# A change to a kernel

A Trainium2 kernel in raw Bass. Each change is traced through the code before it is run; then its result is given, and at the end why.

## The inputs

From the reference program:

~~~python
D_MODEL = 1024
BATCH = 1
SEQ = 512
DEPTH = 2
EXPAND = 2
E_WIDTH = EXPAND * D_MODEL
CONV_W = 3
CHUNK = 128
SG_HEADS = 8
SG_HEAD_DIM = E_WIDTH // SG_HEADS
N_MIXERS = 2
N_A = (DEPTH + 1) // 2
N_B = DEPTH // 2
EPS = 1e-6
kernel_name = "hybrid_shortconv_gmlp_adaln_encoder"
_drawn_inputs = setup_inputs
def setup_inputs(seed: int = 0) -> dict:
    key = jax.random.key(seed)
    ks = jax.random.split(key, 16)
    f32 = jnp.float32
    D, E = D_MODEL, E_WIDTH
    x = jax.random.normal(ks[0], (BATCH, SEQ, D), f32)
    c = jax.random.normal(ks[1], (BATCH, D), f32)
    norm_g = 1.0 + 0.05 * jax.random.normal(ks[2], (DEPTH, D), f32)
    w_mod = 0.2 * D ** -0.5 * jax.random.normal(ks[3], (DEPTH, D, 3 * D), f32)
    b_mod = 0.02 * jax.random.normal(ks[4], (DEPTH, 3 * D), f32)
    a_w_in = D ** -0.5 * jax.random.normal(ks[5], (N_A, D, 4 * E), f32)
    a_w_conv = CONV_W ** -0.5 * jax.random.normal(ks[6], (N_A, E, CONV_W), f32)
    a_w_out = E ** -0.5 * jax.random.normal(ks[7], (N_A, E, D), f32)
    b_w_in = D ** -0.5 * jax.random.normal(ks[8], (N_B, D, 3 * E), f32)
    b_ln_g = 1.0 + 0.05 * jax.random.normal(ks[9], (N_B, E), f32)
    b_ln_b = 0.02 * jax.random.normal(ks[10], (N_B, E), f32)
    b_w_s = CHUNK ** -0.5 * jax.random.normal(ks[11], (N_B, SG_HEADS, CHUNK, CHUNK), f32)
    b_b_s = 1.0 + 0.1 * jax.random.normal(ks[12], (N_B, SG_HEADS, CHUNK), f32)
    b_w_out = E ** -0.5 * jax.random.normal(ks[13], (N_B, E, D), f32)
    final_g = 1.0 + 0.05 * jax.random.normal(ks[14], (D,), f32)
    return {"x": x, "c": c, "norm_g": norm_g, "w_mod": w_mod, "b_mod": b_mod,
            "a_w_in": a_w_in, "a_w_conv": a_w_conv, "a_w_out": a_w_out,
            "b_w_in": b_w_in, "b_ln_g": b_ln_g, "b_ln_b": b_ln_b,
            "b_w_s": b_w_s, "b_b_s": b_b_s, "b_w_out": b_w_out,
            "final_g": final_g}
def setup_inputs(seed=0):
    import zlib
    import numpy as np
    out = dict(_drawn_inputs(seed))
    spreads = {}
    factors = {'norm_g': 5.288, 'b_mod': 3.064, 'b_ln_g': 45.952, 'b_ln_b': 189.746, 'b_b_s': 23.921}
    for name, (base, spread) in spreads.items():
        noise = np.random.default_rng([zlib.crc32(name.encode()), seed]).standard_normal(out[name].shape)
        drawn = base * np.exp(spread * noise) if base else spread * noise
        out[name] = __import__('jax').numpy.asarray(drawn.astype(out[name].dtype))
    for name, factor in factors.items():
        out[name] = (out[name] * factor).astype(out[name].dtype)
    return out
~~~

## The kernel

This version passes the check below. Parts that the changes do not touch are left out, as marked.

~~~python
from contextlib import ExitStack
import numpy as np
import concourse.bass as bass
from concourse import mybir
F32 = mybir.dt.float32
F32R = mybir.dt.float32r
ACT = mybir.ActivationFunctionType
ALU = mybir.AluOpType
P = 128
D = 1024
S = 512
E = 2048
# ... lines 13 to 15 left out
HALF = S // 2
# ... lines 17 to 30 left out
PAIRS = KE // 2
DPAIRS = KD // 2
W_AOUT = 8
W_BV = W_AOUT + 4 * DPAIRS
W_BUZ = W_BV + 16
W_BOUT = W_BUZ
W_END = W_BOUT + 4 * DPAIRS
# ... lines 38 to 42 left out
S_AT = [[q for q, what in enumerate(START_ORDER) if what == f"s{kp}"] for kp in range(4)]
# ... lines 44 to 49 left out
WIDE = 120
WIDE_AT = 32
# ... lines 52 to 56 left out
for _g, _names in enumerate(ORDER):
# ... lines 58 to 64 left out
for _g, _names in enumerate(ORDER_B):
    for _name in _names.split():
        NTH_B[0 if _name == "Q3" and (0, "Q3") not in NTH_B else _g, _name] = len(NTH_B) + 1
N_W = 3584
LOOP_MODS = {1: 10, 2: 12, 3: 14, 4: 16, 5: 18, 6: 8, 7: 9}
# ... lines 70 to 76 stand in the diff
        return Q_RING + 2 * (group - 8) + half
    return Q_START + 12 * ((group - 8) // 2 - 1) + 2 * (group % 2) + half
def late_mods(stage):
    return [m for part in (AOUT_MODS, BOUT_MODS)[stage] for m in part]
# ... lines 81 to 88 left out
def build(nc, stream, xt, cols_d, wst_d, bs_d, out):
    ctx = ExitStack()
    with ctx:
        def sb(name, shape, dt=F32):
            return ctx.enter_context(nc.sbuf_tensor(name, shape, dt))
        def sem(name):
            return ctx.enter_context(nc.semaphore(name))
        base = (nc.sbuf_base + 31) // 32 * 32
        sb("arena", [P, 204 * 256])
# ... lines 98 to 117 left out
        acc_a = at_kb("acc_a", 56, [P, 4, HALF])
        acc_b = at_kb("acc_b", 198, [P, 6, HALF])
# ... lines 120 to 140 left out
        tmp = at_kb("tmp", 176, [P, 4, S])
        work = at_kb("work", 184, [P, 2, S])
        ssum = at_kb("ssum", 196, [P, S])
        cols = sb("cols", [P, N_COL])
        silu_c = sb("silu_c", [P, KD])
        mod = sb("mod", [P, 6 * KD])
        amp = sb("amp", [P, 2 * KD])
        variance = sb("variance", [P, NCH])
        rstd = sb("rstd", [P, NCH])
        ln_rstd = sb("ln_rstd", [P, NCH])
        bstat = sb("bstat", [P, NCH, 4, 6])
# ... lines 152 to 158 stand in the diff
        pp = [ctx.enter_context(nc.psum_tensor(f"pp{b}", [P, S], F32)) for b in range(4)]
        p_aux = ctx.enter_context(nc.psum_tensor("p_aux", [P, 4, S], F32))
        p_small, p_rstd = p_aux[:, 0, :], p_aux[:, 1, :]
        p_pair = [p_aux[:, 2 + u, :] for u in range(2)]
# ... lines 163 to 173 left out
        consts = sem("consts")
        sc_ready = sem("sc_ready")
        acc_used = sem("acc_used")
# ... lines 177 to 183 left out
        stat_sum, var_ready, power_ready = sem("stat_sum"), sem("var_ready"), sem("power_ready")
# ... lines 185 to 195 left out
        z_done_b, y_made_b, x_out, x_back = sem("z_done_b"), sem("y_made_b"), sem("x_out"), [sem(f"x_back{k}") for k in range(4)]
# ... lines 197 to 204 left out
        neg, lo_begun = sem("neg"), sem("lo_begun")
        b11_hi, b11_cut, b2_in = sem("b11_hi"), sem("b11_cut"), [sem(f"b2_in{par}") for par in range(2)]
        t_sum, t_hi_cut, t_cut = sem("t_sum"), sem("t_hi_cut"), sem("t_cut")
        prod, copied, c_sum = sem("prod"), sem("copied"), sem("c_sum")
# ... lines 209 to 214 stand in the diff
            n = CUT_ORDER.index(w)
            return n % RING, 16 * (n // RING + 1)
        def low_made(w):
            n = CUT_ORDER.index(w)
# ... lines 219 to 223 left out
        def small(kp):
            if kp < 2:
                return [p_small[:, WIDE_AT + WIDE * t:WIDE_AT + WIDE * t + 1] for t in range(4)]
            return [p_small[:, 4 * kp + t:4 * kp + t + 1] for t in range(4)]
        def small_pair(kp, first):
            if kp < 2:
                return p_small[:, WIDE_AT:WIDE_AT + 4 * WIDE].rearrange("p (t e) -> p t e", e=WIDE)[:, first:first + 2, 0]
            return p_small[:, 4 * kp + first:4 * kp + first + 2]
# ... lines 232 to 249 left out
        def staged(layer, k, at):
            return tmp[:, k % 4, at] if layer else hf[:, k, at]
# ... lines 252 to 260 left out
        def _(sp):
            for k in range(4):
                sp.dma_start(x_s[:, 2 * k:2 * k + 2, :], xt[:, 2 * k:2 * k + 2, :]).then_inc(x_in[k], 16)
            for q, what in enumerate(START_ORDER[:Q_RING]):
# ... lines 265 to 275 left out
                else:
                    n = CUT_ORDER.index(what)
# ... lines 278 to 288 left out
            def load_mod(i, half):
                if i > 1 or half:
                    sp.wait_ge(m_used, 2 * i + half - 2)
# ... lines 292 to 311 left out
            def load_late_mod(stage, n):
                mods = late_mods(stage)
                if n < len(mods):
                    k = n + stage * len(late_mods(0))
                    if k >= 4:
                        sp.wait_ge(m_used, N_LOOP_MODS + k - 3)
# ... lines 318 to 338 left out
            for j in range(DPAIRS):
                for s in range(4):
                    if j or s:
                        load_late(W_AOUT + 4 * j + s + AHEAD + 4)
                    for _ in range(len(AOUT_MODS[j][2 * s:2 * s + 2])):
# ... lines 344 to 366 left out
            for g in range(2):
                pair_used_b(PAIRS - 1, g)
                for half in range(2):
                    load_late(W_BOUT + 2 * g + half, known=True)
# ... lines 371 to 395 left out
            for n in range(KD):
                half, k = n // DPAIRS, 2 * (n % DPAIRS)
# ... lines 398 to 402 left out
        def _(pool):
            pool.memset(ident[:, :], 0.0).then_inc(consts, 1)
            pool.memset(ones[:, :], 1.0).then_inc(consts, 1)
            pool.wait_ge(consts, 2)
            pool.affine_select(out=ident[:, :], in_=ident[:, :], compare_op=ALU.not_equal, fill=1.0, base=0,
# ... lines 408 to 413 stand in the diff
                pool.dma_start(wl_b[g][:, B_2:B_11].bitcast(F32), raw[:, 2 * g + 1, :],
                               accum_op=ALU.add).then_inc(b2_in_b[g], 16)
            for k in range(N_RSQRT):
                if k == 3:
# ... lines 418 to 421 left out
                if k == 0:
                    for n, w in enumerate(BY_DMA):
                        slot = w_at(w)[0]
                        pool.wait_ge(neg_w, n + 1)
                        pool.dma_start(w_lo_s[:, w % 4, :].bitcast(F32), raw[:, slot, :],
                                       accum_op=ALU.add).then_inc(w_lo_in[slot], 16)
                    with pool.Fori(1, PAIRS) as i:
                        for g in range(4):
# ... lines 430 to 432 left out
                            pool.dma_start(wl[par][:, B_2:B_11].bitcast(F32), raw[:, 2 * par + 1, :],
                                           accum_op=ALU.add).then_inc(b2_in[par], 16)
                    pool.wait_ge(y_made, PAIRS)
                if k == 3:
                    with pool.Fori(0, PAIRS - 1) as i:
# ... lines 438 to 445 left out
        def _(act):
# ... lines 447 to 450 left out
            def cut_hi(w, slot, land, first=False, to=w_hi):
# ... lines 452 to 454 left out
                act.activation(to[:, slot[0], :], raw[:, slot[1], :], ACT.Copy).then_inc(hi_cut, 1)
            def cut_hi_start(w):
                slot, land = w_at(w)
                cut_hi(w, (w % 4, slot), land, first=w <= AHEAD, to=w_hi_s)
                if w in BY_DMA:
                    act.activation(w_lo_s[:, w % 4, :], raw[:, slot, :], ACT.Copy, scale=-1.0).then_inc(neg_w, 1)
# ... lines 461 to 464 left out
            def h_tiles(layer, done, tiles, at):
                for k in tiles:
                    act.wait_ge(h_scaled, done + k + 1)
# ... lines 468 to 475 left out
                    act.wait_ge(h_made, done + k + 1)
                    act.activation(h_hi[:, k, at], staged(layer, k, at), ACT.Copy).then_inc(h_hi_cut, 1)
# ... lines 478 to 483 left out
            for kp, before, after in ((0, [0], [2]), (1, [1], []), (2, [3, 5], [4, 6]), (3, [7], [])):
                if kp == 0:
                    act.wait_ge(consts, 3)
                    act.wait_ge(power_ready, 1)
                    act.wait_ge(sq_added, SQ_START)
                    for st in range(2):
                        ins = act.activation(work[:, 0, P * st:P * (st + 1)], ident[:, :], ACT.Copy,
# ... lines 491 to 504 left out
            def cut_b11(i, g, first=False):
# ... lines 506 to 511 left out
                act.activation(hi, b11, ACT.Copy).then_inc(b11_hi, 1)
# ... lines 513 to 518 left out
            def neg_b2(i, g):
                par = g % 2
                act.activation(wl[par][:, B_2:B_11], raw[:, 2 * par + 1, :], ACT.Copy, scale=-1.0).then_inc(neg, 1)
            def hi_t(i, g, n, first=False):
# ... lines 523 to 526 left out
                act.activation(wh[g % 2][:, at], wt[g % 2][:, at], ACT.Copy).then_inc(t_hi_cut, 1)
            def copy_p(i, g, n, early=False):
# ... lines 529 to 531 left out
                act.activation(pc[:, g % 2, (0, 2, 1)[n], :], bank_a[g % 2][:, 0:HALF], ACT.Copy).then_inc(copied, 1)
            def hi_s(n):
                act.wait_ge(s_sum, (1, 2, 4, 3)[n])
                act.activation(s_hi[:, n, :, :], s_f[:, n, :, :], ACT.Copy).then_inc(s_hi_cut, 1)
            def conv_centre(i, u):
                act.wait_ge(conv_in, i)
                if u == 0:
                    act.wait_ge(y_made, i)
# ... lines 540 to 546 left out
            for u in range(2):
                act.wait_ge(blocks, FREE + 9)
                act.activation(tmp[:, 2 + u, :], pp[u][:, :], ACT.Copy).then_inc(cg_ready, 1)
# ... lines 550 to 554 left out
            for u in range(2):
                act.wait_ge(xh_used, u + 1)
                act.activation(work[:, u, :], tmp[:, 2 + u, :], ACT.Copy,
                               scale=cols[:, C_CONV + KE + u:C_CONV + KE + u + 1]).then_inc(conv_first, 1)
            hi_s(2)
            for u in range(2):
                act.wait_ge(blocks, FREE + 10 + u + 1)
                act.activation(tmp[:, u, :], p_pair[u][:, :], ACT.Silu).then_inc(sz_ready, 1)
# ... lines 563 to 604 left out
            def cut_hi_first(w):
                act.wait_ge(landed[w % 4], 16 * (w // 4 + 15))
                act.wait_ge(prod, made(PAIRS - 1, 2, "Q3"))
                act.activation(w_hi[:, w % 4, :], raw[:, w % 4, :], ACT.Copy).then_inc(hi_cut, 1)
            def y_high(n, name):
                act.wait_ge(prod, made(PAIRS - 1, 3, name))
                act.wait_ge(y_made, n + 1)
                act.activation(y_hi[:, 2 * n:2 * n + 2, :], y32[:, 2 * n:2 * n + 2, :], ACT.Copy).then_inc(y_hi_cut, 1)
            beside_first()
            with act.Fori(1, PAIRS - 1) as i:
# ... lines 615 to 631 left out
            y_high(2, "Q7")
            y_high(3, "Q3")
            cut_hi_first(W_AOUT + 2)
            for n in range(4, PAIRS):
# ... lines 636 to 641 stand in the diff
                    act.wait_ge(sq_added, 2 * j + (SQ_START + SQ_STEPS * layer + 1))
                    act.activation(tmp[:, 2 + u, :], x_of[layer][:, bass.ds(2 * j + u, 1), :] if not isinstance(j, int)
                                   else x_of[layer][:, 2 * j + u, :], ACT.Square).then_inc(sq_ready, 1)
            def square_half(layer, half):
                for u in range(2):
                    act.wait_ge(x_updated, X_STEPS * layer + FREE + 1 + 6 + 2 * half + u + 1)
                    if half == 1:
                        act.wait_ge(stat_sum, 2 * layer + 2)
                    act.activation(work[:, 1, HALF * u:HALF * (u + 1)], x_of[layer][:, 6 + u, halves[half]],
                                   ACT.Square).then_inc(sq_ready, 1)
# ... lines 652 to 657 stand in the diff
                act.activation(rs_bc[:, n * S:(n + 1) * S], p_pair[n][:, :], ACT.Copy).then_inc(sv_used, 1)
            last = W_AOUT // 4 + DPAIRS - 1
            cut_hi_late(last, 0)
            square_half(0, 0)
# ... lines 662 to 684 left out
            def hi_s_b(n):
                act.wait_ge(s_sum_b, (1, 2, 4, 3)[n])
                act.activation(s_hi[:, n, :, :], s_f[:, n, :, :], ACT.Copy).then_inc(s_hi_cut_b, 1)
            def free_b(i, g, name):
                if not isinstance(i, int) or i:
                    act.wait_ge(prod_b, made_b(i - 1, g, name))
                elif g:
# ... lines 692 to 694 left out
            def cut_b11_b(i, g):
# ... lines 696 to 698 left out
                act.activation(wh_b[g][:, B_11:N_W].rearrange("p (k e) -> p k e", e=P), r[:, :, 0, :],
                               ACT.Copy).then_inc(b11_hi_b, 1)
            def hi_b2_b(i, g):
                act.wait_ge(landed[2 * g + 1], landed_b(i))
                free_b(i, g, "Q3")
                act.activation(wh_b[g][:, B_2:B_11], raw[:, 2 * g + 1, :], ACT.Copy)
            def neg_b2_b(g):
                act.activation(wl_b[g][:, B_2:B_11], raw[:, 2 * g + 1, :], ACT.Copy, scale=-1.0).then_inc(neg_b, 1)
            def hi_t_b(i, g, n):
# ... lines 708 to 710 left out
                act.activation(wh_b[g][:, at], wt_b[g][:, at], ACT.Copy).then_inc(t_hi_cut_b, 1)
            def copy_p_b(i, g, n):
                act.wait_ge(prod_b, made_b(i, g, ("Q1", "Q6", "Q7")[n]))
                act.wait_ge(c_sum_b, of_b(i, g, 3, OFF - 3))
                act.activation(pc_b[:, g, (0, 2, 1)[n], :], bank_a_b[g][:, 0:HALF], ACT.Copy).then_inc(copied_b, 1)
            def gelu_u(i):
                for u in range(2):
                    act.wait_ge(c_sum_b, of_b(i, 0, 3, OFF + 2 + u))
                    act.activation(tmp[:, 2 + u, :], tmp[:, 2 + u, :], ACT.Gelu, scale=(1.0, -1.0)[u]).then_inc(u_done, 1)
            def silu_z_b(i):
                for u in range(2):
                    act.wait_ge(c_sum_b, of_b(i, 1, 3, OFF + 2 + u))
                    act.activation(tmp[:, u, :], tmp[:, u, :], ACT.Silu, scale=(1.0, -1.0)[u]).then_inc(z_done_b, 1)
# ... lines 724 to 762 left out
            with act.Fori(1, PAIRS - 1) as i:
# ... lines 764 to 767 left out
            def cut_hi_first_b(w):
                act.wait_ge(landed[w % 4], 16 * (w // 4 + 15 + UZ_SLOTS // 4))
                act.wait_ge(prod_b, made_b(PAIRS - 1, 1, "Q5"))
                act.activation(w_hi_b[:, w % 4, :], raw[:, w % 4, :], ACT.Copy).then_inc(hi_cut, 1)
            def y_high_b(n, name):
                act.wait_ge(prod_b, made_b(PAIRS - 1, 1, name))
                act.wait_ge(y_made_b, n + 1)
                act.activation(y_hi[:, 2 * n:2 * n + 2, :], y32[:, 2 * n:2 * n + 2, :], ACT.Copy).then_inc(y_hi_cut, 1)
# ... lines 776 to 783 left out
            y_high_b(2, "Q7")
            y_high_b(3, "Q3")
            cut_hi_first_b(W_BOUT + 2)
            y_high_b(4, "Q3")
            y_high_b(5, "Q3")
# ... lines 789 to 797 stand in the diff
            square_half(1, 1)
        @block.tensor
        def _(pe):
            for s in free_at_start["pe"]:
                pe.sem_inc(s, FREE)
            def unit(out, stationary, rhs_hi, rhs_lo, kts, first, last, beside=None):
                for n, kt in enumerate(kts):
                    hi, lo = stationary(n)
                    if beside is not None:
# ... lines 807 to 809 left out
                    mm = pe.matmul(out, lo, rhs_hi(kt), start=False, stop=last and n == len(kts) - 1)
                return mm
            def weights(ring, u, of=None):
                return lambda n: tuple(a[:, ring, 256 * n + P * u:256 * n + P * (u + 1)]
                                       for a in (of or (w_hi, w_lo)))
            def rows(a, at=ALL):
                return lambda kt: a[:, kt, at]
            def keep_clock(n):
# ... lines 818 to 834 stand in the diff
                for st in range(2):
                    pe.matmul(p_half[half][:, st:st + 1], ssum[:, HALF * half + P * st:HALF * half + P * (st + 1)],
                              ones[:, 0:1], start=st == 0, stop=False, skip_group_check=True)
                pe.wait_ge(sq_ready, KD + SQUARES * layer + 6 + 2 * half + 2)
                for st in range(2):
                    mm = pe.matmul(p_half[half][:, st:st + 1], work[:, 1, HALF + P * st:HALF + P * (st + 1)],
                                   ones[:, 0:1], start=False, stop=True, skip_group_check=True)
                mm.then_inc(stat_sum, 1)
            def broadcast(out, n, at):
                pe.wait_ge(diag_ready, n)
                pe.matmul(out, ones[:, :], work[:, 0, at], start=True, stop=True).then_inc(rstd_bc, 1)
            def start_columns(kp):
                pe.wait_ge(s_used, 4 * (kp + 1) - sum(S_DIRECT[:kp + 1]))
                for t in range(4):
                    mm = pe.matmul(small(kp)[t], acc_s[:, kp % 2, P * t:P * (t + 1)], ones[:, 0:1],
                                   start=not S_DIRECT[kp], stop=True, skip_group_check=S_DIRECT[kp] > 0)
                mm.then_inc(acc_used, 1)
            def direct_columns(kp, j):
                slot, land = s_at(kp, j)
                pe.wait_ge(ms_in[slot], land)
                for n in range(2):
                    for t in range(4):
                        mm = pe.matmul(p_small[:, WIDE_AT + WIDE * t:WIDE_AT + WIDE * (t + 1)],
                                       raw_s[:, slot, S * n + P * t:S * n + P * (t + 1)], silu_w[:, 2 * j + n, :],
                                       start=j == 0 and n == 0 and t == 0, stop=False, skip_group_check=True)
                mm.then_inc(direct_done, 1)
            pe.wait_ge(consts, 3)
# ... lines 862 to 865 left out
            for st in range(NCH):
                mm = pe.matmul(p_rstd[:, st:st + 1], ssum[:, P * st:P * (st + 1)], ones[:, 0:1], start=True, stop=True)
            mm.then_inc(stat_sum, 1)
# ... lines 869 to 875 left out
            for kp in range(4):
                w = (0, 1, 3, 4)[kp]
                pe.wait_ge(hi_cut, CUT_ORDER.index(w) + 1)
# ... lines 879 to 882 left out
                for n in range(2):
                    k = 2 * kp + n
                    pe.wait_ge(h_hi_cut, k + 1)
                    for s in (w_hi_s, w_lo_s):
                        if n == 0 and s is w_lo_s:
                            pe.wait_ge(*low_made(w))
                        for b in range(2):
                            for u in range(2):
                                part(b, u, n, s, h_hi, s is w_hi_s and k == 0, False)
                    pe.wait_ge(h_cut, k + 1)
                    for b in range(2):
                        for u in range(2):
                            mm = part(b, u, n, w_hi_s, h_lo, False, k == KD - 1)
                        if n == 1:
                            mm.then_inc(blocks, 1)
# ... lines 898 to 901 left out
                for u in range(2):
                    for n in range(2):
                        k = 2 * kp + n
                        at = slice(256 * (k % 4) + P * u, 256 * (k % 4) + P * (u + 1))
                        mm = unit(p_pair[u][:, :], lambda _: (w_hi_s[:, w % 4, at], w_lo_s[:, w % 4, at]),
                                  rows(h_hi), rows(h_lo), (k,), k == 0, k == KD - 1)
                    if kp % 2:
                        mm.then_inc(blocks, 1)
# ... lines 910 to 918 left out
            def product(out, at, width, par, hi_of, lo_of, fresh, layer=0):
                for k in range(4):
# ... lines 921 to 923 left out
                    mm = pe.matmul(out, lo, hi_of(k), start=False, stop=k == 3, skip_group_check=not fresh)
                mm.then_inc((prod, prod_b)[layer], 1)
# ... lines 926 to 935 left out
            def q5(i, g):
# ... lines 937 to 939 left out
                if g % 2:
                    pe.wait_ge(y_made, 1)
# ... lines 942 to 951 left out
            def q2(i, g):
                pe.wait_ge(b2_in[g % 2], of_slot(i, g, 0))
                pe.wait_ge(c_sum, of_pair(i, g, 3, OFF - 4))
                if g % 2:
                    pe.wait_ge(y_made, 1)
# ... lines 957 to 963 left out
            with pe.Fori(1, PAIRS) as i:
# ... lines 965 to 990 left out
            def out_product(layer, w0, j):
                for s in range(4):
                    out_slot(layer, w0, j, s)
                    for u in range(2):
# ... lines 995 to 1001 stand in the diff
            def last_out_product(layer, w0):
                for half in range(2):
                    for s in range(4):
                        out_slot(layer, w0, DPAIRS - 1, s)
                        for u in range(2):
                            if s == 0 and half == 1:
                                pe.wait_ge(x_updated, X_STEPS * layer + FREE + 6 + u)
                            mm = unit(pp[last_bank(layer, half) + u][:, 0:HALF], weights(s, u, out_ring[layer]), rows(y_hi, halves[half]),
                                      rows(y_lo, halves[half]), range(4 * s, 4 * s + 4), s == 0, s == 3)
                            if half == 1:
                                mm.then_inc(blocks, 1)
                            elif s == 3:
                                mm.then_inc(half_done, 1)
# ... lines 1015 to 1018 left out
            for j in range(DPAIRS - 1):
# ... lines 1020 to 1024 left out
            for n in range(2):
                mm = pe.matmul(p_pair[n].rearrange("q (h p) -> q h p", p=P), ones[:, :], ws[:, 4 * n:4 * n + 4, :],
                               start=True, stop=True)
            mm.then_inc(rs_summed, 1)
# ... lines 1029 to 1037 left out
            for half in range(2):
# ... lines 1039 to 1042 left out
                for s in range(4):
                    pe.wait_ge(consumed, W_BV + s + Q_MINUS_W + 1)
                    for n in range(2):
                        pe.wait_ge(h_cut, KD * (1 + half) + 2 * s + n + 1)
                        for st in (2 * half, 2 * half + 1):
                            mm = v_tile(st, s, n)
                            if half == 1 and n == 1:
                                mm.then_inc(blocks, 1)
# ... lines 1051 to 1055 left out
                if half == 0:
                    mm.then_inc(half_done, 2)
            with pe.Fori(1, 4) as c:
                for s in range(4):
                    pe.wait_ge(consumed, 4 * c + (W_BV + s + Q_MINUS_W + 1))
                    for st in range(NCH):
                        if s == 0:
                            pe.wait_ge(v_gelu, 4 * c + (st - 3))
                        for n in range(2):
                            mm = v_tile(st, s, n)
                        if st % 2:
                            mm.then_inc(blocks, 1)
# ... lines 1068 to 1092 left out
            def mix(i):
                pe.wait_ge(sv_used, 2 * i + 2)
                pe.wait_ge(vn_cut, 4 * i + 4)
                for u in range(2):
                    for n in range(NCH):
                        at = slice(P * n, P * (n + 1))
                        mm = pe.matmul(p_aux[:, u, at], vn[:, u, at], ws[:, bass.ds(i, 1), :].rearrange("q h p -> q (h p)"),
                                       start=True, stop=True)
                    mm.then_inc(sv_done, 1)
# ... lines 1102 to 1128 left out
        def _(dve):
# ... lines 1130 to 1135 left out
            def step(ins):
                ins.then_inc(dve_step, 1)
                at[0] = at[0] + 1
                return at[0]
# ... lines 1140 to 1160 left out
            def start_tile(kp, kt):
# ... lines 1162 to 1165 left out
                if kt > 2 * S_DIRECT[kp]:
                    dve.wait_ge(*start_at)
                    ins = dve.scalar_tensor_tensor(out=a, in0=w, scalar=silu_c[:, kt:kt + 1], in1=a,
# ... lines 1169 to 1179 left out
            def mod_half(src, landed_at, group, half, n, wait_acc=None):
                dve.wait_ge(*landed_at)
                if wait_acc is not None:
                    dve.wait_ge(acc_used, wait_acc)
                if half:
                    dve.wait_ge(m_used, n)
                a = acc_b[:, bass.ds(group, 1), :].rearrange("p a e -> p (a e)") if not isinstance(group, int) else group_acc(group)
                for k in range(4):
# ... lines 1188 to 1191 left out
                    else:
                        if k:
                            after(at[0])
                        ins = dve.scalar_tensor_tensor(out=a, in0=w, scalar=silu_c[:, kt:kt + 1], in1=a,
# ... lines 1196 to 1198 left out
                    else:
                        ins.then_inc(m_used, 1)
# ... lines 1201 to 1209 left out
            def add_squares(layer, ready, n, src, where):
                dve.wait_ge(sq_ready, ready + (KD + SQUARES * layer))
                dve.wait_ge(sq_added, n + (SQ_START + SQ_STEPS * layer))
                dve.tensor_tensor(ssum[:, where], ssum[:, where], src, ALU.add).then_inc(sq_added, 1)
            def rsqrt(k, src, scale, n):
                dve.tensor_scalar(variance[:, 0:n], src, scale, EPS, ALU.mult, ALU.add).then_inc(var_ready, 1)
# ... lines 1216 to 1232 left out
            def cut_h_tile(done, k, where):
                dve.wait_ge(h_hi_cut, done + k + 1)
# ... lines 1235 to 1240 left out
            for k in range(1, KD):
# ... lines 1242 to 1244 left out
                dve.tensor_tensor(ssum[:, :], ssum[:, :] if k > 1 else x_squared(0), x_squared(k),
                                  ALU.add).then_inc(sq_added, 1)
# ... lines 1247 to 1256 left out
            def start_amp(kp):
                dve.wait_ge(acc_used, kp + 1)
# ... lines 1259 to 1302 left out
            def s_sum_at(n):
                out = s_f[:, n, :, :]
                if n == 0:
                    dve.wait_ge(h_made, KD)
                    ins = dve.tensor_tensor(out, h_part(1, 1), h_part(1, 0), ALU.subtract)
                elif n == 2:
                    ins = dve.tensor_tensor(out, h_part(0, 0), h_part(1, 0), ALU.subtract)
                else:
                    dve.wait_ge(s_sum, (n + 1) // 2)
                    ins = dve.scalar_tensor_tensor(out=out, in0=s_f[:, n // 2, :, :], scalar=-1.0,
# ... lines 1313 to 1318 left out
            def t_sums(i, g):
# ... lines 1320 to 1326 left out
                dve.tensor_tensor(wt[par][:, 0:1024].rearrange("p (u k e) -> p u k e", u=2, e=P), b1, b_2,
                                  ALU.add).then_inc(t_sum, 1)
                dve.wait_ge(t_sum, of_pair(i, g, 3, 1))
                dve.tensor_tensor(t2, t1, b2[:, 1, :, :], ALU.add).then_inc(t_sum, 1)
                dve.wait_ge(t_sum, of_pair(i, g, 3, 2))
                dve.tensor_tensor(t4, t2, b2[:, 0, :, :], ALU.add).then_inc(t_sum, 1)
# ... lines 1333 to 1344 left out
            def c_second(g, part, add):
                out, c = gates[g % 4][:, 1, part], bank_c[g % 2][:, 0:HALF]
                if g % 4 == 1:
                    ins = dve.scalar_tensor_tensor(out=out, in0=c, scalar=-1.0, in1=add, op0=ALU.mult,
                                                   op1=ALU.subtract)
                else:
                    ins = dve.tensor_tensor(out, c, add, ALU.add)
# ... lines 1352 to 1356 left out
            def c_first(i, g):
                dve.wait_ge(prod, made(i, g, "Q4"))
                dve.tensor_tensor(gates[g % 4][:, 0, :], bank_b[g % 2][:, :],
                                  pc[:, g % 2, 0:2, :].rearrange("p a e -> p (a e)"), ALU.add).then_inc(c_sum, 1)
# ... lines 1361 to 1363 left out
            def conv_input(i):
                dve.wait_ge(c_sum, of_pair(i, 1, 3, OFF + 3))
                dve.tensor_tensor(tmp[:, 2:4, :], tmp[:, 2:4, :], tmp[:, 0:2, :], ALU.mult).then_inc(conv_in, 1)
# ... lines 1367 to 1381 left out
            def make_y(i, n):
                after(n)
                dve.wait_ge(c_sum, of_pair(i, 3, 3, OFF + 3))
                dve.tensor_tensor(y32[:, bass.ds(2 * i, 2), :], work[:, :, :], tmp[:, 0:2, :],
                                  ALU.mult).then_inc(y_made, 1)
            def y_low(nth, made=None):
                n = nth % PAIRS
                dve.wait_ge(y_hi_cut, made or nth + 1)
# ... lines 1390 to 1416 left out
            for u in range(2):
                after(n[u])
                dve.wait_ge(blocks, FREE + 14 + u + 1)
                ins = dve.tensor_tensor(y32[:, u, :], work[:, u, :], pp[2 + u][:, :], ALU.mult)
                ins.then_inc((bg_used, y_made)[u], 1)
# ... lines 1422 to 1490 left out
            def update_x(layer, j):
                for u in range(2):
# ... lines 1493 to 1495 left out
                    dve.scalar_tensor_tensor(out=xa, in0=pp[2 * layer + u][:, :], scalar=gate(layer, 2 * j + u), in1=xa,
                                             op0=ALU.mult, op1=ALU.add).then_inc(x_updated, 1)
                for u in range(2):
                    add_squares(layer, 2 * j + (u + 1), 2 * j + (u + 1), tmp[:, 2 + u, :], ALL)
            def update_half(layer, half):
                w = (W_AOUT, W_BOUT)[layer]
                for u in range(2):
                    if half == 0:
                        dve.wait_ge(half_done, 4 * layer + u + 1)
                    else:
                        dve.wait_ge(blocks, 8 * (DPAIRS - 1) + FREE + 2 * w + 6 + u + 1)
                    xa = x_of[layer][:, 6 + u, halves[half]]
                    dve.scalar_tensor_tensor(out=xa, in0=pp[last_bank(layer, half) + u][:, 0:HALF],
                                             scalar=gate(layer, 6 + u), in1=xa,
                                             op0=ALU.mult, op1=ALU.add).then_inc(x_updated, 1)
                    if u == 0 and layer == 1:
                        add_half(layer, half)
            def add_half(layer, half):
                add_squares(layer, 6 + 2 * half + 1, 6 + half + 1, work[:, 1, 0:HALF], halves[half])
# ... lines 1515 to 1520 stand in the diff
                                  cols[:, C_BMOD + col:C_BMOD + col + src[1] - src[0]], ALU.add).then_inc(mod_read, 1)
                dve.wait_ge(mod_read, nth)
            for j in range(DPAIRS - 1):
                for s in range(4):
                    if j == 0 and s == 0:
                        y_low(4)
                        y_low(5)
                    cut_lo_late(j + W_AOUT // 4, s)
                    if j == 0 and s == 0:
                        y_low(6)
# ... lines 1531 to 1536 stand in the diff
                update_x(0, j)
            n = W_AOUT // 4 + DPAIRS - 1
            cut_lo_late(n, 0)
            add_bias(2 * KD + 6, (6, 24), 7, 2)
            step(dve.scalar_tensor_tensor(
                out=amp[:, KD:2 * KD], in0=mod[:, 4 * KD:5 * KD], scalar=1.0,
                in1=cols[:, C_NORM + KD:C_NORM + 2 * KD], op0=ALU.add, op1=ALU.mult))
# ... lines 1544 to 1578 left out
            def v_parts(c, sts):
                for st in sts:
# ... lines 1581 to 1583 left out
                    step(dve.bn_stats(bstat[:, st, bass.ds(c, 1), :], part))
            def s_part(n, k):
# ... lines 1586 to 1588 left out
                if n in (0, 2):
                    a = (1, 1) if n == 0 else (0, 0)
                    if k < 2:
                        of = (h_hi, h_lo)[k]
                        step(dve.tensor_tensor((out, low)[k], part(of, *a), part(of, 1, 0), ALU.subtract))
                    else:
                        after(at[0])
                        dve.tensor_tensor(out, out, low, ALU.add).then_inc(s_sum_b, 1)
                else:
                    if k == 0:
                        dve.wait_ge(s_sum_b, (n + 1) // 2)
                        step(dve.scalar_tensor_tensor(out=out, in0=s_f[:, n // 2, :, :], scalar=-1.0,
# ... lines 1601 to 1609 left out
            def t_sums_b(i, g):
# ... lines 1611 to 1621 left out
                dve.tensor_tensor(wt_b[g][:, 0:1024].rearrange("p (u k e) -> p u k e", u=2, e=P), b1, b_2,
                                  ALU.add).then_inc(t_sum_b, 1)
                dve.wait_ge(t_sum_b, of_b(i, g, 3, 1))
                dve.tensor_tensor(t2, t1, b2[:, 1, :, :], ALU.add).then_inc(t_sum_b, 1)
                dve.wait_ge(t_sum_b, of_b(i, g, 3, 2))
                dve.tensor_tensor(t4, t2, b2[:, 0, :, :], ALU.add).then_inc(t_sum_b, 1)
# ... lines 1628 to 1638 left out
            def c_22_b(i, g):
                dve.wait_ge(prod_b, made_b(i, g, "Q5"))
                dve.wait_ge(copied_b, of_b(i, g, 3, OFF + 3))
                dve.tensor_tensor(gates_b[g][:, 1, halves[1]], bank_c_b[g][:, 0:HALF], pc_b[:, g, 1, :],
                                  ALU.add).then_inc(c_sum_b, 1)
            def c_first_b(i, g):
                dve.wait_ge(prod_b, made_b(i, g, "Q4"))
                dve.tensor_tensor(gates_b[g][:, 0, :], bank_b_b[g][:, :],
                                  pc_b[:, g, 0:2, :].rearrange("p a e -> p (a e)"), ALU.add).then_inc(c_sum_b, 1)
            def c_12_b(i, g):
                dve.wait_ge(prod_b, made_b(i, g, "Q3"))
                dve.tensor_tensor(gates_b[g][:, 1, halves[0]], bank_c_b[g][:, 0:HALF], pc_b[:, g, 2, :],
                                  ALU.add).then_inc(c_sum_b, 1)
# ... lines 1652 to 1685 left out
            def normalise(i):
                dve.wait_ge(sv_done, 2 * i + FREE)
                for st in range(NCH):
                    at_st = slice(P * st, P * (st + 1))
                    src = y32[:, 2 * i:2 * i + 2, at_st] if isinstance(i, int) else y32[:, bass.ds(2 * i, 2), at_st]
                    dve.tensor_scalar(vn[:, :, at_st], src, mv[:, st, 0:1], ln_rstd[:, st:st + 1], ALU.subtract,
                                      ALU.mult).then_inc(vn_cut, 1)
            def mixed(i):
                n = []
                for u in range(2):
                    n.append(step(dve.scalar_tensor_tensor(
                        out=term[:, u, :], in0=rs_bc[:, bass.ds(P * i, P)],
                        scalar=cols[:, bass.ds(2 * i + (C_LNB + u), 1)], in1=bs_bc[:, bass.ds(P * i, P)],
                        op0=ALU.mult, op1=ALU.add)))
                if not isinstance(i, int) or i > 0:
                    dve.wait_ge(y_made_b, i)
                for u in range(2):
# ... lines 1703 to 1705 left out
                    dve.scalar_tensor_tensor(out=work[:, u, :].rearrange("p (b e) -> p b e", e=P),
                                             in0=p_aux[:, u, :].rearrange("p (b e) -> p b e", e=P),
                                             scalar=cols[:, bass.ds(2 * i + (C_LNG + u), 1)], in1=tb,
                                             op0=ALU.mult, op1=ALU.add).then_inc(sv_used, 1)
            def times_u(i):
                dve.wait_ge(sv_used, 2 * i + 4)
                dve.wait_ge(u_done, 2 * i + 2)
                step(dve.tensor_tensor(work[:, :, :], work[:, :, :], tmp[:, 2:4, :], ALU.mult))
            def times_z(i, n):
# ... lines 1715 to 1717 left out
                dve.tensor_tensor(out, work[:, :, :], tmp[:, 0:2, :], ALU.mult).then_inc(y_made_b, 1)
# ... lines 1719 to 1735 left out
            def while_z(i):
# ... lines 1737 to 1744 left out
                if not isinstance(i, int) or i > 0:
                    dve.wait_ge(y_made_b, i)
# ... lines 1747 to 1761 left out
            dve.wait_ge(y_made_b, last)
# ... lines 1763 to 1774 left out
            for j in range(DPAIRS - 1):
                for s in range(4):
                    if j == 0 and s == 0:
                        y_low(PAIRS + 6)
                        y_low(PAIRS + 7)
                    cut_lo_late(j + W_BOUT // 4, s, 1)
# ... lines 1781 to 1786 stand in the diff
                update_x(1, j)
            cut_lo_late(W_BOUT // 4 + DPAIRS - 1, 0, 1)
            dve.wait_ge(x_back[3], 16)
            for half in range(2):
# ... lines 1791 to 1802 left out
def _stream(w_mod, a_in, a_out, b_in, b_out):
# ... lines 1804 to 1809 left out
    for j in range(DPAIRS):
# ... lines 1811 to 1816 left out
    for j in range(DPAIRS):
# ... lines 1818 to 1824 left out
    def from_order(order, i, base):
        for n, what in enumerate(order):
            if not isinstance(what, str):
                yield w[base + what]
            elif what[0] == "s":
# ... lines 1830 to 1833 left out
    q = list(from_order(START_ORDER, 0, 0))
# ... lines 1835 to 1859 left out
~~~

## The check

Each version is built for the chip and then run in the instruction-level simulator with its race detector on. The run must end, and the outputs must be finite and agree with the reference within bounds. A version can fail by a data race, a semaphore race, a deadlock, NaN or inf, wrong values, a read of memory that it has not written, or a refusal by the build. The simulator fills memory that was never written with NaN and refuses most reads of bytes that still belong to an earlier tile.

## Change 1, to the kernel above

~~~diff
--- before.py
+++ after.py
@@ -70,7 +70,14 @@
 AOUT_MODS = [[(13, 0), (13, 1)], [(15, 0), (15, 1), (17, 0), (17, 1)], [(19, 0), (19, 1), (11, 0), (11, 1)], []]
 BOUT_MODS = [[(20, 0), (20, 1)], [(21, 0), (21, 1), (22, 0), (22, 1)], [(23, 0), (23, 1)]]
 ACC_AT = {10: 0, 12: 1, 14: 2, 16: 3, 18: 4, 8: 5, 9: 6, 13: 7, 15: 8, 17: 9, 19: 0, 11: 1, 20: 0, 21: 1, 22: 2, 23: 3}
-COLUMNS = [[[8, 9, 10, 12], [14, 16, 18, 13], [15, 17, 19, 11]], [[20], [21, 22], [23]]]
+COLUMNS = [[[(8, 0), (8, 1), (9, 0), (9, 1), (10, 0), (10, 1)],
+            [(12, None), (14, None), (16, None), (18, None)],
+            [(13, None), (15, None), (17, None), (19, None), (11, None)]],
+           [[(20, 0), (20, 1)], [(21, None), (22, None)], [(23, 0), (23, 1)]]]
+FOLDS = {(0, 0, 3): ([12, 14, 16, 18], 0, 0), (0, 1, 2): ([13, 15, 17], 4, 6), (0, 2, 2): ([19, 11], 0, 10),
+         (1, 1, 2): ([21, 22], 0, 16)}
+FOLD_AT = {g: at + n for groups, at, _ in FOLDS.values() for n, g in enumerate(groups)}
+PH = P // 2
 N_LOOP_MODS = 2 * len(LOOP_MODS)
 def mod_q(group, half):
     if group < 10:
@@ -152,7 +159,14 @@
         mv = sb("mv", [P, NCH, 2])
         ident = sb("ident", [P, P])
         minus_half = sb("minus_half", [P, NCH])
+        side = sb("side", [P, 2])
         ones = sb("ones", [P, P])
+        def fold_src(groups):
+            k = ACC_AT[groups[0]]
+            return acc_b[:, k:k + len(groups), :] if k < 6 else acc_a[:, k - 6:k - 6 + len(groups), :]
+        def fold_dst(groups):
+            n = FOLD_AT[groups[0]]
+            return tmp[:, 0:2, :].rearrange("p a (k e) -> p (a k) e", e=P)[:, n:n + len(groups), :]
         def group_acc(group):
             k = ACC_AT[group]
             return acc_b[:, k, :] if k < 6 else acc_a[:, k - 6, :]
@@ -209,6 +223,7 @@
         conv_in, conv_mid, z_done, y_made, y_hi_cut = (sem(n) for n in ("conv_in", "conv_mid", "z_done", "y_made",
                                                                        "y_hi_cut"))
         m_in, m_used, mod_read = sem("m_in"), sem("m_used"), sem("mod_read")
+        fold_moved, folded = sem("fold_moved"), sem("folded")
         ml_in = [sem(f"ml_in{b}") for b in range(4)]
         x_again = [sem(f"x_again{k}") for k in range(4)]
         def w_at(w):
@@ -408,6 +423,12 @@
                                pattern=[[-1, P]], channel_multiplier=1).then_inc(consts, 1)
             pool.memset(minus_half[:, :], -0.5).then_inc(consts, 1)
             pool.wait_ge(consts, 4)
+            pool.memset(side[0:PH, 0:1], 1.0).then_inc(consts, 1)
+            pool.memset(side[0:PH, 1:2], 0.0).then_inc(consts, 1)
+            pool.wait_ge(consts, 6)
+            pool.memset(side[PH:P, 0:1], 0.0).then_inc(consts, 1)
+            pool.memset(side[PH:P, 1:2], 1.0).then_inc(consts, 1)
+            pool.wait_ge(consts, 8)
             def low_b(i, g):
                 pool.wait_ge(neg_b, of_b(i, g, 1, 1))
                 pool.sem_inc(lo_begun_b, 1)
@@ -636,6 +657,20 @@
                 y_high(n, "Q3")
             act.dma_start(ws[:, :, :].rearrange("q h p -> q (h p)"), wst_d[:, :]).then_inc(ws_in, 16)
             act.dma_start(bs_bc[:, :], bs_d[:, :]).then_inc(bs_in, 16)
+            def fold_move(layer, j, s):
+                if (layer, j, s) not in FOLDS:
+                    return
+                groups, _, known = FOLDS[layer, j, s]
+                src, dst = fold_src(groups), fold_dst(groups)
+                act.wait_ge(m_used, N_LOOP_MODS + known)
+                if layer == 0 and j == 2:
+                    act.wait_ge(acc_used, 6)
+                if j == 0:
+                    act.wait_ge(y_made, PAIRS)
+                elif layer:
+                    act.wait_ge(y_made_b, PAIRS)
+                act.activation(dst[0:PH], src[PH:P, :, 0:P], ACT.Copy)
+                act.activation(dst[PH:P], src[0:PH, :, P:2 * P], ACT.Copy).then_inc(fold_moved, 1)
             def square_x(layer, j):
                 for u in range(2):
                     act.wait_ge(x_updated, 2 * j + (X_STEPS * layer + FREE + u + 2))
@@ -652,6 +687,7 @@
             for j in range(DPAIRS - 1):
                 for s in range(4):
                     cut_hi_late(j + W_AOUT // 4, s)
+                    fold_move(0, j, s)
                 square_x(0, j)
             act.wait_ge(rs_summed, 1)
             for n in range(2):
@@ -789,9 +825,10 @@
             silu_z_b(last)
             for n in range(6, PAIRS):
                 y_high_b(n, "Q3")
-            with act.Fori(0, DPAIRS - 1) as j:
+            for j in range(DPAIRS - 1):
                 for s in range(4):
                     cut_hi_late(j + W_BOUT // 4, s, 1)
+                    fold_move(1, j, s)
                 square_x(1, j)
             cut_hi_late(W_BOUT // 4 + DPAIRS - 1, 0, 1)
             square_half(1, 0)
@@ -818,17 +855,26 @@
                 for _ in range(n):
                     pe.matmul(pp[3][:, 0:P], ones[:, :], ones[:, :], start=True, stop=True)
             def column(layer, j, n):
-                group, t = COLUMNS[layer][j][n // 2], n % 2
+                group, t = COLUMNS[layer][j][n]
                 if n == 0:
                     if layer:
                         pe.wait_ge(sv_used, 2 + KE)
                     done = N_LOOP_MODS + layer * len(late_mods(0))
-                    pe.wait_ge(m_used, done + ((0, 2, 10), (2, 6, 8))[layer][j])
+                    if t is not None:
+                        pe.wait_ge(m_used, done + ((0, 2, 10), (2, 6, 8))[layer][j])
+                    else:
+                        pe.wait_ge(consts, 8)
+                        pe.wait_ge(folded, ((0, 1, 3), (0, 4, 0))[layer][j])
                     pe.wait_ge(mod_read, ((0, 1, 1), (2, 3, 4))[layer][j])
-                at = 2 * (group - (8, 20)[layer]) + t
-                mm = pe.matmul(p_small[:, at:at + 1], group_acc(group)[:, P * t:P * (t + 1)], ones[:, 0:1],
-                               start=True, stop=True)
-                if n == 2 * len(COLUMNS[layer][j]) - 1:
+                at = 2 * (group - (8, 20)[layer])
+                if t is None:
+                    k = FOLD_AT[group]
+                    mm = pe.matmul(p_small[:, at:at + 2], tmp[:, k // 4, P * (k % 4):P * (k % 4 + 1)], side[:, :],
+                                   start=True, stop=True)
+                else:
+                    mm = pe.matmul(p_small[:, at + t:at + t + 1], group_acc(group)[:, P * t:P * (t + 1)], ones[:, 0:1],
+                                   start=True, stop=True)
+                if n == len(COLUMNS[layer][j]) - 1:
                     mm.then_inc(acc_used, 1)
             def half_sums(layer, half):
                 pe.wait_ge(sq_added, SQ_START + SQ_STEPS * layer + 1 + 6 + half + 1)
@@ -995,7 +1041,7 @@
                         if s == 0:
                             pe.wait_ge(x_updated, 2 * j + (X_STEPS * layer + FREE + u))
                         def beside(n):
-                            if s == 3 and 4 * u + n < 2 * len(COLUMNS[layer][j]):
+                            if s == 3 and 4 * u + n < len(COLUMNS[layer][j]):
                                 column(layer, j, 4 * u + n)
                         unit(pp[2 * layer + u][:, :], weights(s, u, out_ring[layer]), rows(y_hi), rows(y_lo),
                              range(4 * s, 4 * s + 4), s == 0, s == 3, beside).then_inc(blocks, 1)
@@ -1515,6 +1561,14 @@
             def start_rstd(k, half):
                 dve.wait_ge(stat_sum, k if k < 4 else k - 1)
                 rsqrt(k, p_half[half][:, 0:2], 1.0 / D, 2)
+            def fold_add(layer, j, s):
+                if (layer, j, s) not in FOLDS:
+                    return
+                groups, nth = FOLDS[layer, j, s][0], list(FOLDS).index((layer, j, s))
+                src, dst = fold_src(groups), fold_dst(groups)
+                dve.wait_ge(fold_moved, nth + 1)
+                step(dve.tensor_tensor(dst[0:PH], dst[0:PH], src[0:PH, :, 0:P], ALU.add))
+                dve.tensor_tensor(dst[PH:P], dst[PH:P], src[PH:P, :, P:2 * P], ALU.add).then_inc(folded, 1)
             def add_bias(col, src, used, nth):
                 dve.wait_ge(acc_used, used)
                 dve.tensor_tensor(mod[:, col:col + src[1] - src[0]], p_small[:, src[0]:src[1]],
@@ -1531,6 +1585,7 @@
                         y_low(7)
                     for group, half in AOUT_MODS[j][2 * s:2 * s + 2]:
                         late_mod(group, half)
+                    fold_add(0, j, s)
                 if j == 0:
                     add_bias(2 * KD, (0, 6), 5, 1)
                 dve.wait_ge(x_again[j], 16)
@@ -1781,6 +1836,7 @@
                     if s < 2:
                         for group, half in BOUT_MODS[j][2 * s:2 * s + 2]:
                             late_mod(group, half)
+                    fold_add(1, j, s)
                 first, end = ((0, 2), (2, 6), (6, 8))[j]
                 add_bias(5 * KD + first, (first, end), 8 + j, 3 + j)
                 dve.wait_ge(x_back[j], 16)
~~~

### Trace

1. Hunks, in order.
 - Tables: `COLUMNS` becomes (group, t) pairs. `FOLDS` has four entries, and `FOLD_AT` and `PH = 64` are new.
 - Buffers: `side` [P,2] is added. `fold_src` gives views of `acc_b`/`acc_a`, and `fold_dst` gives 128-wide blocks of `tmp[:, 0:2, :]`.
 - Semaphores `fold_moved` and `folded`.
 - Pool: four memsets of `side`, taking `consts` to 8.
 - Act: `fold_move`, called in both out loops. The layer 1 loop changes from `Fori` to Python `for`.
 - PE: `column` takes one entry per call. A folded entry is one matmul of N=2 against `side`. The `beside` bound and the last-entry test change.
 - DVE: `fold_add`, called after the late mods in both layers.

2. Arithmetic. Is the folded column the same sum? Act writes `dst[0:PH]` = src rows 64..127, columns 0..127, and DVE adds rows 0..63 of the same columns. Rows 64..127 of dst hold src rows 0..63, columns 128..255, plus rows 64..127 of them. Column 0 of `side` is 1 on rows 0..63 and 0 below; column 1 is the reverse. The product out[m,0] is therefore the full partition sum for t=0, and out[m,1] for t=1. They land in `at`, `at + 1`, as the former pair did.

3. Slots of the sources, from `ACC_AT`. 12,14,16,18 sit at 1,2,3,4, so `acc_b[:, 1:5]`. 13,15,17 sit at 7,8,9, so `acc_a[:, 1:4]`, inside its four. 19,11 sit at 0,1. 21,22 sit at 1,2. All are contiguous and in group order. Destination blocks are 0..3, 4..6, 0..1 and 0..1, of the eight available. `tmp[:, k // 4, P * (k % 4):...]` agrees: k=6 is tmp[:,1,256:384], the seventh block.

4. Columns covered. Layer 0, j=0: 8,9,10 give p_small 0..5, and `add_bias(2 * KD, (0, 6), 5, 1)` needs exactly these. j=1: 12,14,16,18 give 8,9,12,13,16,17,20,21. j=2: 13,15,17,19,11 give 10,11,14,15,18,19,22,23,6,7. The later read of 6..23 is complete. Layer 1: 20 gives 0,1; 21,22 give 2..5; 23 gives 6,7, matching (0,2),(2,6),(6,8). A start matmul clears bits and not data in the bank, per the Trainium skill's PSUM page, so finished columns survive.

5. Does `acc_used` keep its count? Calls are 4u+n = 0..7, and lengths are 6,4,5 and 2,2,2. Each reaches `len - 1` once: 5,6,7 and 8,9,10, as `add_bias` expects with 8+j. The `mod_read` wait stays at n==0, so PE's next writes to the p_small bank follow DVE's read.

6. Are accumulators finished when Act reads them? `known` is 0: all 14 loop mods. At (0,1,2) it is 6: 13 in j=0, then 15 and 17 in j=1 at s=0,1. At (0,2,2) it is 10. At (1,1,2) it is 16 = 10+2+4. DVE's own reads follow `fold_moved`, which follows that wait, so the same-engine read after write has a semaphore chain.

7. Could a fold source be overwritten early? Group 11 reuses slot 1 (group 12), which was formerly read in j=0. Its `acc_used` wait is in an unprinted line and might be 5. Even so, DVE passed `dve.wait_ge(fold_moved, 1)` at step (0,3), so Act has finished reading, and between DVE's own read and its write stand the `after(at[0])` waits of `mod_half`, on DVE instructions issued after that read. Group 20 reuses 19's slot, 21 reuses 11's, 22 reuses 14's and 23 reuses 16's: all follow fold_moved 3 or 1. PE no longer reads these.

8. Is `tmp[:, 0:2, :]` free? In layer 0 its last reader is `make_y`, ending in `y_made`; the first fold waits for `y_made` ≥ 8. Squares use `tmp[:, 2 + u, :]`, a different half. Fold two uses blocks 4..6, after fold one on Act. Fold three rewrites blocks 0,1, which PE read in column j=1; `act.wait_ge(acc_used, 6)` closes that, and it covers DVE's earlier add through `folded`. Layer 1's fold waits for `y_made_b` ≥ 8, after `times_z`.

9. Next writers after the folds. Layer 1's `staged` tiles use `tmp[:, k % 4, at]`. The DVE passes `add_bias(..., 7, 2)` before making amp, so scaled tiles issued by DVE follow column j=2. The first writer of those tiles is not printed; `h_tiles` on Act waits for `h_scaled`. Any arena alias of 176..180 KB in the out phase is likewise in unprinted lines.

10. Does `folded` cover both halves of dst? The first add only carries `step`, and the second carries `folded`. The skill's VectorE page says the next op does not start until the pipe empties, so the first add is complete by then. On Act the first copy has no increment, and the second has `fold_moved`; ScalarE is strict FIFO, and `hi_b2_b` leaves a copy unsignalled in the same manner. The two copies write different partitions. The extra `dve_step` is counted by `at[0]` in unrolled code.

11. Operands. Act reads at partition 64 and writes at 0, and the reverse, both SBUF; the skill states no rule against an output start that differs from the input's. DVE inputs start together, at 0 and 0 or 64 and 64, so the two-quadrant hazard never arises. Free patterns are [n,128] in three dimensions. Partitions come from dim 0, since only free dims were rearranged. The matmul is fp32 on fp32, K=128, N=2, within one bank.

12. `side` bytes: the four memsets cover all four quadrants of (row half, column). PE waits for `consts` ≥ 8 on the folded entries. Existing waits on 3 come from lower counts, and the new memsets issue only after 4, so no older wait can be met by a new increment before its own.

13. Deadlock walk. Step (0,3): Act needs old counts only, DVE waits for Act, and PE needs folded 1 only at j=1 s=3. Step (1,2): Act waits for m_used 20, whose DVE work is at (1,1) and whose loads on SP wait for no cut past those of step (0,0), which Act already issued. Step (2,2): Act waits for acc_used 6 from PE (1,3), which needs folded 1 and earlier cuts. It also waits for m_used 24, from DVE (2,1). PE at (2,3) waits for folded 3. Act and DVE reach (2,2) with ring slots freed by PE's earlier slots, as `cut_hi_first(W_AOUT + 2)` and the closing `cut_hi_late(last, 0)` imply a lead of three. Layer 1 at (1,2) waits for m_used 30 from (1,0),(1,1), and PE needs folded 4 at (1,3). No cycle appears.

14. The unrolled Act loop in layer 1: `square_x` has an int branch, and `cut_hi_late(W_BOUT // 4 + DPAIRS - 1, 0, 1)` already took an int for that layer. The counts do not change. `side` adds 8 bytes per partition beside the arena; the total cannot be formed from the printed lines, and the growth is negligible.

15. Weighing. Counts, sums and reuse all close on printed lines. The riskiest new access is Act's third fold over blocks 0,1 that PE read, closed by `act.wait_ge(acc_used, 6)`. What remains is the unprinted arena map and builder acceptance of the partition-shifting copies. The forecast is a pass.

Verdict before the run: it passes the check (chance of passing: 82 in 100).

### Result

The version passed the check. It also gave the right result on a Trainium2 chip.

## Why change 1 passed

A near version failed with a data race:

~~~text
RaceCondition: Serialization hazard (Pool instruction with Q7 core 0 writing SBUF partitions 64-79 then Pool instruction with Q7 core 4 writing SBUF partitions 64-79): the earlier instruction is Pool instruction #13 and engine Pool is only synchronized with Pool instructions through #9 when the current instruction issues; two Q7 cores both reading, or both writing, the same 16 SBUF partitions at the same time can corrupt data and hang the Pool engine (seen on trn2 hardware). Make the Pool engine wait for the earlier instruction's completion before it issues the current one.
Earlier instruction:
[cut]
~~~

From that version to this one:

~~~diff
--- before.py
+++ after.py
@@ -426,6 +426,8 @@
             pool.memset(side[0:PH, 0:1], 1.0).then_inc(consts, 1)
             pool.memset(side[0:PH, 1:2], 0.0).then_inc(consts, 1)
+            pool.wait_ge(consts, 6)
             pool.memset(side[PH:P, 0:1], 0.0).then_inc(consts, 1)
             pool.memset(side[PH:P, 1:2], 1.0).then_inc(consts, 1)
+            pool.wait_ge(consts, 8)
             def low_b(i, g):
                 pool.wait_ge(neg_b, of_b(i, g, 1, 1))
~~~

The easiest place to break is the Pool engine's four half-height memsets of `side`. The settled rule counts Q7 cores from an operand's start partition. In `side[PH:P, 1:2]` core 0 therefore writes partitions 64-79, while in a 128-partition operand starting at 0 that block belongs to core 4. The message states the hazard and asks for a completion wait; the GPSIMD page says consecutive Pool instructions are no barrier between cores.

The near version lacked both added waits. Its message names #13, core 0 on 64-79, then core 4 on 64-79, with Pool synchronized only through #9. Four memsets follow `pool.wait_ge(consts, 4)`, so #13 is likely the last one, `side[PH:P, 1:2]`. The current instruction is likely a later full-height Pool operation, whose line is not printed.

`pool.wait_ge(consts, 8)` makes all four memsets complete first. `pool.wait_ge(consts, 6)` separates memsets on partitions 0-63 from memsets on 64-127, which share no partitions; a version with only the wait for 8 was not run. The folds hold by their counts: `m_used` 14, 20, 24 and 30, and `acc_used` 6 before blocks 0 and 1 are reused.

The trace in hindsight. The forecast was right, but no step reached the Pool core hazard. Step 12 checks the memsets only for coverage, PE's wait for 8 and older `consts` waits; steps 2 to 8 do close the fold's arithmetic, columns and reuse. Step 10 gives a wrong reason for "so the first add is complete by then". The VectorE page calls the DRAIN a start-to-start gap, not a data-visibility fence, and `folded` is attached only to the second add. The conclusion itself agrees with that page's model of held instructions: the second add's operands start in another quadrant than the first's, so it starts only when every earlier Vector instruction has finished. The run and the chip result show no failure there. Step 15 names the third fold as riskiest, whereas the near run failed at Pool. Step 9 and the ring lead and SP loads in step 13 rest on left-out lines. The pass settles the arena alias and the acceptance of the partition-shifting copies.

To carry over. When a change adds Pool compute instructions that start at a partition other than 0, map each Q7 core from that start and check for a completion wait or an explicit drain before the next Pool instruction in which a different core also reads, or also writes, the same 16 partitions (both reading, or both writing).
